# A change to a kernel

A Trainium2 kernel in raw Bass. Each change is traced through the code before it is run; then its result is given, and at the end why.

## The inputs

From the reference program:

~~~python
D_MODEL = 1024
BATCH = 1
SEQ = 512
DEPTH = 2
BRANCH_WIDTH = 512
N_BRANCHES = 3
SWA_Q_HEADS = 8
SWA_KV_HEADS = 2
SWA_GROUP = SWA_Q_HEADS // SWA_KV_HEADS
SWA_HEAD_DIM = BRANCH_WIDTH // SWA_Q_HEADS
WINDOW = 128
N_BUCKETS = 32
MAX_DISTANCE = 128
CONV_CHANNELS = BRANCH_WIDTH
CONV_WIDTH = 31
MLA_HEADS = 8
MLA_Q_RANK = 256
MLA_KV_RANK = 128
MLA_NOPE_DIM = 64
MLA_ROPE_DIM = 32
MLA_V_DIM = BRANCH_WIDTH // MLA_HEADS
ROPE_THETA = 10000.0
Q_BLOCK = 128
D_FF = 4 * D_MODEL
EPS = 1e-6
NEG_INF = -1e30
IN_SPLIT_SIZES = (
    SWA_Q_HEADS * SWA_HEAD_DIM,
    SWA_KV_HEADS * SWA_HEAD_DIM,
    SWA_KV_HEADS * SWA_HEAD_DIM,
    2 * CONV_CHANNELS,
    MLA_Q_RANK,
    MLA_KV_RANK,
    MLA_ROPE_DIM,
    N_BRANCHES * D_MODEL,
)
IN_COLS = sum(IN_SPLIT_SIZES)
IN_SPLIT_POINTS = tuple(sum(IN_SPLIT_SIZES[: i + 1]) for i in range(len(IN_SPLIT_SIZES) - 1))
GRID_W = 64
CTX_LEN = 256
F32 = jnp.float32
A_HEADS = 4
A_QK_DIM = 64
A_V_DIM = 2 * A_QK_DIM
def setup_inputs(seed=0):
    out = dict(first_inputs(seed))
    for name, value in second_inputs(seed + 1).items():
        if name != "x":
            out[name + "_2"] = value
    return out
def setup_inputs(seed=0):
    import zlib
    import numpy as np
    out = dict(_drawn_inputs(seed))
    spreads = {}
    factors = {'swa_sinks': 8.0,
     'g_q_norm': 8.0,
     'g_kv_norm': 5.289,
     'b_dw': 2.92,
     'b_conv_ln': 5.789,
     'l0_norm1_2': 4.492,
     'l0_lam_q1_2': 5.845,
     'l0_lam_k1_2': 3.059,
     'l0_lam_q2_2': 8.0,
     'l0_lam_k2_2': 8.0,
     'l0_subln_2': 5.529,
     'l0_w2_f_2': 8.0,
     'l0_w2_b_2': 8.0,
     'l0_a0_2': 8.0,
     'l0_lnx_w_2': 8.0,
     'l0_lnx_b_2': 30.43,
     'l1_norm1_2': 2.926,
     'l1_norm2_2': 3.063,
     'l1_conv_b_2': 28.349,
     'l1_a_log_f_2': 3.648,
     'l1_d_skip_2': 64.0,
     'l1_ssm_norm_2': 25.604,
     'l1_gk_b_f_2': 8.0,
     'l1_gk_b_b_2': 8.0,
     'l1_gla_norm_2': 8.0,
     'l0_norm2_2': 4.138}
    for name, (base, spread) in spreads.items():
        noise = np.random.default_rng([zlib.crc32(name.encode()), seed]).standard_normal(out[name].shape)
        drawn = base * np.exp(spread * noise) if base else spread * noise
        out[name] = __import__('jax').numpy.asarray(drawn.astype(out[name].dtype))
    for name, factor in factors.items():
        out[name] = (out[name] * factor).astype(out[name].dtype)
    return out
~~~

## The kernel

This version passes the check below. Parts that the changes do not touch are left out, as marked.

~~~python
import math
from collections import Counter
from contextlib import ExitStack
import numpy as np
import concourse.bass as bass
from concourse import mybir
F32 = mybir.dt.float32
F32R = mybir.dt.float32r
I32 = mybir.dt.int32
ALU = mybir.AluOpType
ACT = mybir.ActivationFunctionType
AX = mybir.AxisListType.X
P = 128
BANK = 512
D_MODEL, SEQ, CTX, DEPTH, D_FF = 1024, 512, 256, 2, 4096
# ... lines 16 to 20 left out
    parts, at, col = [], {}, 0
# ... lines 22 to 27 left out
        at[name] = (col, a.shape[1])
# ... lines 29 to 39 left out
        for to in (64, 96):
# ... lines 41 to 56 left out
    row, to = i[:, None] % 64, np.arange(64)[None, :]
# ... lines 58 to 84 left out
    def __init__(self, nc):
        self.nc, self.n, self.stale, self.live = nc, 0, [], []
        self.cleared = None
    def sem(self, name):
        cm = self.nc.semaphore(f"{name}_{self.n}")
        self.n += 1
        self.live.append((cm, cm.__enter__()))
        return self.live[-1][1]
# ... lines 93 to 111 left out
    def __init__(self, eng, done):
        self.eng, self.done, self.n = eng, done, 0
# ... lines 114 to 118 left out
    def __init__(self, nc, ctx):
        self.nc, self.ph, self.named = nc, Phases(nc), Counter()
        self.ps = ctx.enter_context(nc.psum_tensor("banks", [P, 8, BANK], F32))
        part = [2, KD, P]
        self.ring_at = -(-nc.sbuf_base // 32) * 32
        self.ring, (self.w_hi, self.w_lo) = self.shared(
            ctx, "weight_ring", [P, RING_FLOATS], [("weights_hi", part), ("weights_lo", part)])
        self.consts = ctx.enter_context(self.tensor("consts", [P, CONSTS.shape[1]], F32))
        self.stat = ctx.enter_context(self.tensor("stat", [P, 64], F32))
# ... lines 128 to 133 left out
        at = -(-self.nc.sbuf_base // 32) * 32
# ... lines 135 to 141 left out
        at, width = CONST_AT[name]
# ... lines 143 to 149 left out
    def __init__(self, kit, name, first, second):
        self.kit, self.sources = kit, (first, second)
        self.landed, self.held = zip(*(kit.ph.held_sem(f"{name}_landed{s}") for s in range(2)))
    def __call__(self, sp):
        part = 2 * KD * P
        raw = self.kit.ring[:, 2 * part:4 * part].rearrange("p (s k n) -> p s k n", s=2, k=KD)
# ... lines 156 to 160 left out
    def __init__(self, kit, name, tokens, in_place=None, low_place=None, fetch=None, high_place=None, row=None):
        self.fetch, self.high_place, self.row = fetch, high_place, row
        self.kit, self.name, self.tokens, self.in_place, self.x_lo = kit, name, tokens, in_place, low_place
        self.ctx = ExitStack()
    def __enter__(self):
        kit, nc, name, sem = self.kit, self.kit.nc, self.name, self.kit.ph.sem
        part = 2 * KD * P
        self.w_hi, self.w_lo = kit.w_hi, kit.w_lo
        self.raw = kit.ring[:, 2 * part:4 * part].rearrange("p (s k n) -> p s k n", s=2, k=KD)
# ... lines 170 to 238 left out
    def __init__(self, kit, name, x, gain, slots, total, row):
        self.kit, self.x, self.gain, self.slots, self.total, self.row = kit, x, gain, slots, total, row
        self.squared, self.totalled, self.summed, self.stepped, self.rooted, self.spread, self.placed = (
            kit.ph.sem(f"{name}_row_{s}") for s in
            ("squared", "totalled", "summed", "stepped", "rooted", "spread", "placed"))
        self.stat = kit.stat[:, 0:SEQ // P]
        self.bank = kit.ps[:, 7, :]
# ... lines 246 to 285 left out
    def __init__(self, kit, name, x, tokens, slots=None):
        self.kit, self.x, self.tokens, self.slots = kit, x, tokens, slots
        self.total = kit.ring[:, 8192:8192 + tokens]
        self.squared, self.gathered = (kit.ph.sem(f"{name}_{s}") for s in ("res_squared", "res_gathered"))
# ... lines 290 to 301 left out
def gemm(kit, name, weights, n_cols, rhs, tokens, evacuate, engine="scalar", following=None, settle=None, latent_only=(), row=None,
         given=False, beside=None, gather=None, **places):
    ph, ps = kit.ph, kit.ps
# ... lines 305 to 319 left out
    with Split(kit, name, tokens, row=row, **places) as split:
# ... lines 321 to 326 left out
        with ph as block:
# ... lines 328 to 364 left out
            def evacuation(eng, i, t):
                eng.wait_ge(summed, i * 4 + (t + 1))
                evacuate(eng, i * 4 + t, banks(t, i * 4 + t if latent_only else None)).then_inc(emptied, 1)
# ... lines 368 to 449 left out
    def __init__(self, kit, name, x, tokens, gain, shift, hi, lo, row, slots, gathered=True, scratch=None):
        self.kit, self.x, self.tokens, self.gain, self.shift, self.hi, self.lo = kit, x, tokens, gain, shift, hi, lo
        self.row, self.slots, self.gathered, self.scratch = row, slots, gathered, scratch
        self.blocks = tokens // P
        both = tokens != SEQ
        self.cells = [(0, CTX, 1, 0), (CTX, SEQ, CTX + 2, 1)] if both else [(0, SEQ, 2, 1)]
        self.heads = slice(0, CTX + 2, CTX + 1) if both else slice(0, 2)
        self.stat = kit.stat[:, 0:self.blocks]
        self.total = kit.ring[:, 8192:8192 + tokens] if gathered else scratch[2]
        self.x_rounded, self.x_ready, self.squared, self.totalled = (
            kit.ph.sem(f"{name}_{s}") for s in ("high", "ready", "row_squared", "row_totalled"))
        self.summed, self.stepped, self.rooted, self.spread, self.placed = (
            kit.ph.sem(f"{name}_row_{s}") for s in ("summed", "stepped", "rooted", "spread", "placed"))
    def spans(self, latent_only=False):
# ... lines 464 to 466 left out
    def pieces(self, slot, latent_only=False):
# ... lines 468 to 535 left out
        for t0, w, at, n in self.cells:
# ... lines 537 to 539 left out
    def scale(self, dve, banks, slot, latent_only=False):
# ... lines 541 to 543 left out
def affine_gemm(kit, name, weights, n_cols, affine, store, fetch, fresh=True, low=False, latent_only=(), following=None,
                settle=None, beside=None, room=4, loads=None):
    ph, ps = kit.ph, kit.ps
# ... lines 547 to 551 left out
    with Split(kit, name, affine.tokens, low_place=affine.lo, high_place=affine.hi, fetch=fetch) as split:
        summed, emptied, stored = (ph.sem(f"{name}_{s}") for s in ("summed", "emptied", "stored"))
        with ph as block:
# ... lines 555 to 585 left out
            def _(act):
# ... lines 587 to 590 left out
                def place(t):
# ... lines 592 to 594 left out
                    store(act, t, affine.pieces(t % 2, t in latent_only)).then_inc(stored, 1)
# ... lines 596 to 620 left out
            def _(dve):
                def scale(t):
# ... lines 623 to 625 left out
                    affine.scale(dve, banks(t), t % 2, t in latent_only).then_inc(emptied, 1)
# ... lines 627 to 674 left out
def norm(kit, name, x, tiles, tokens, gain, out, eps=EPS, shift=None, squares=None, group=None,
         factor=1.0, times=None, early=None, store=None, gathered=False, first=None):
    ph, ps = kit.ph, kit.ps
# ... lines 678 to 771 left out
    ph, ps = kit.ph, kit.ps
# ... lines 773 to 873 left out
def to_channels(kit, name, y_tok, blocks, out, gain=None, place=None, early=None):
    ph, ps = kit.ph, kit.ps
    turned, taken = ph.sem(f"{name}_turned"), ph.sem(f"{name}_taken")
    with ph as block:
# ... lines 878 to 891 left out
        def _(dve):
            for b in range(blocks):
                dve.wait_ge(turned, b + 1)
                src, dst = ps[:, b % 8, :].rearrange("p (c n) -> p c n", c=4), out[:, 0:4, b * P:(b + 1) * P]
# ... lines 896 to 906 left out
WINDOW, SWA_HEADS, MLA_HEADS, TAPS = 128, 8, 8, 31
BLOCKS = SEQ // P
# ... lines 909 to 914 left out
def opening(kit, d, x2, pack1_sb, pack_sb, cols, cvec, cos_sin, bias_dram, bias, stored, fetch):
    nc, ph, ps = kit.nc, kit.ph, kit.ps
# ... lines 917 to 921 left out
    with ExitStack() as ctx:
# ... lines 923 to 932 left out
        stepped, spread_out, cut, compared, made, taken, reduced, bent, rope_done, zeroed = (
            ph.sem(f"open_{s}") for s in ("stepped", "spread", "cut", "compared", "made", "taken", "reduced", "bent",
# ... lines 935 to 949 left out
        with ph as block:
            @block.sync
            def _(sp):
# ... lines 953 to 957 left out
                sp.dma_start(pack_sb[:, :], d["pack2"]).then_inc(pack_in, 16)
# ... lines 959 to 971 left out
            def _(act):
# ... lines 973 to 975 left out
                act.activation(sig[:, :], cols("c", 16), ACT.Sigmoid).then_inc(bent, 1)
# ... lines 977 to 983 left out
            def _(pe):
                pe.wait_ge(cut, 2)
                for c in range(chunks):
                    pe.wait_ge(compared, c + 1)
                    for j in range(BLOCKS):
                        x = reached[:, c % 2, j * BANK:(j + 1) * BANK]
                        own = slice(96 - 32 * j, 96 - 32 * j + P)
# ... lines 991 to 994 left out
            def _(dve):
# ... lines 996 to 1002 left out
                for b in range(BLOCKS):
                    own = slice(32 * b, 32 * b + 32)
# ... lines 1005 to 1021 left out
                dve.wait_ge(bent, 1)
# ... lines 1023 to 1041 left out
class Gates:
    def __init__(self, kit, w_in, x, row, staged, logits, ckv, kpe):
        self.w_in, self.x, self.staged, self.logits, self.ckv, self.kpe = w_in, x, staged, logits, ckv, kpe
        self.row = row
        self.held = []
        def sem(name):
            handle, entry = kit.ph.held_sem(f"gates_{name}")
            self.held.append(entry)
            return handle
        self.landed, self.stored = [sem(f"landed{s}") for s in range(2)], [sem(f"stored{s}") for s in range(3)]
        self.rounded, self.ready, self.summed, self.emptied = (
            sem(n) for n in ("rounded", "ready", "summed", "emptied"))
        part = 2 * KD * P
        self.w_hi, self.w_lo = kit.w_hi, kit.w_lo
        self.raw = kit.ring[:, 2 * part:3 * part].rearrange("p (s k n) -> p s k n", s=2, k=KD)
        self.banks = [kit.ps[:, 5 + n, :] for n in range(2)]
    def load(self, sp, n):
        if n >= GATE_TILES:
            return
        at = AT_CKV + n * P if n < 2 else AT_GATES + (n - 2) * P
        if n >= 2:
            sp.wait_ge(self.ready, n - 1)
        sp.dma_start(self.raw[:, n % 2], self.w_in[:, :, at:at + P]).then_inc(self.landed[n % 2], 16)
# ... lines 1065 to 1074 left out
    def round(self, act, n):
        if n < GATE_TILES:
# ... lines 1077 to 1079 left out
            act.activation(self.w_hi[:, n % 2], self.raw[:, n % 2], ACT.Copy).then_inc(self.rounded, 1)
# ... lines 1081 to 1123 left out
class Taps:
    def __init__(self, kit, pack, u, y):
        self.pack, self.u, self.y, self.n = pack, u, y, 0
        self.done, self.held = kit.ph.held_sem("conv_tapped")
    def __call__(self, dve, count):
        for n in range(self.n, min(self.n + count, 4 * TAPS)):
            t, c = n // 4, n % 4
            tap, src = self.pack("taps", c * TAPS + t), self.u[:, c, t:t + SEQ]
# ... lines 1132 to 1141 left out
def grouped_attention(kit, name, groups, gates, plan, taps, taps_per_group, y, opening=None, beside=None,
                      closing=None):
    ph, ps = kit.ph, kit.ps
# ... lines 1145 to 1153 left out
        at = u % 2 * 24 + 4 * k
# ... lines 1155 to 1287 left out
class WindowBeside:
    def __init__(self, kit, gates, load_bias, kpe, cos_sin, keys, gated):
        self.kit, self.gates, self.load_bias, self.kpe, self.cos_sin = kit, gates, load_bias, kpe, cos_sin
        self.keys, self.gated = keys, gated
        self.spread, self.timed, self.folded, self.placed = (
            kit.ph.sem(f"kpe_{s}") for s in ("spread", "timed", "folded", "placed"))
# ... lines 1294 to 1320 left out
    def scalar(self, act, u):
        if u == 2:
            rows = slice(64, P)
            act.wait_ge(self.folded, 1)
            act.wait_ge(self.gated, 4)
            act.activation(self.keys[rows, 0, :], self.kit.ps[rows, 7, :], ACT.Copy).then_inc(self.placed, 1)
def window_attention(kit, proj, pack, gates, taps, plan, load_bias, biased, bias, side, u, kpe, cos_sin, y):
    nc, ph, ps = kit.nc, kit.ph, kit.ps
# ... lines 1329 to 1331 left out
    padded, turned, valued, swapped, bent, gated = (
        ph.sem(f"window_{s}") for s in ("padded", "v_turned", "valued", "swapped", "bent", "gated"))
    beside = WindowBeside(kit, gates, load_bias, kpe, cos_sin, latent_keys, gated)
    no_previous = ph.sem("win_no_previous")
    def opening(block):
# ... lines 1337 to 1361 left out
        def _(act):
# ... lines 1363 to 1366 left out
            for c in range(4):
                act.activation(proj[:, N_U + 4 + c, :], proj[:, N_U + 4 + c, :], ACT.Sigmoid).then_inc(bent, 1)
# ... lines 1369 to 1371 left out
        def _(dve):
# ... lines 1373 to 1378 left out
            for c in range(4):
                dve.wait_ge(bent, c + 1)
                dve.tensor_tensor(u[:, c, TAPS - 1:], proj[:, N_U + c, :], proj[:, N_U + 4 + c, :], ALU.mult)\
                    .then_inc(gated, 1)
            dve.wait_ge(gated, 4)
            gates.dve(dve, (0, 1))
    groups = []
    for b in range(BLOCKS):
        for kv in range(2):
# ... lines 1388 to 1393 left out
            own = bias[:, b % 2, 4 * kv:4 * kv + 4, :]
# ... lines 1395 to 1411 left out
class ConvNorm:
    def __init__(self, kit, pack, y, sq):
        self.kit, self.pack, self.y, self.sq = kit, pack, y, sq
        self.stat = kit.stat[:, 0:BLOCKS]
        self.averaged, self.summed, self.centred, self.squared, self.totalled, self.stepped = (
            kit.ph.sem(f"conv_{s}") for s in ("averaged", "summed", "centred", "squared", "totalled", "stepped"))
        self.rooted, self.spread, self.normed, self.bent, self.finished = (
            kit.ph.sem(f"conv_{s}") for s in ("rooted", "spread", "normed", "bent", "finished"))
# ... lines 1420 to 1435 left out
    def act(self, act, n):
# ... lines 1437 to 1444 left out
        if n in (10, 11):
            for c in (2 * n - 20, 2 * n - 19):
                act.wait_ge(self.normed, c + 1)
                act.activation(sq[:, c, :], y[:, c, :], ACT.Sigmoid, bias=self.pack("b_ln", c)).then_inc(self.bent, 1)
    def dve(self, dve, n):
# ... lines 1450 to 1472 left out
        if n in (11, 12):
            for c in (2 * n - 22, 2 * n - 21):
                dve.wait_ge(self.bent, c + 1)
                dve.scalar_tensor_tensor(out=y[:, c, :], in0=y[:, c, :], scalar=self.pack("b_ln", c),
                                         in1=sq[:, c, :], op0=ALU.add, op1=ALU.mult).then_inc(self.finished, 1)
def latent_prepare(kit, proj, pack, gates, taps, w_q_up, w_kv_up, cos_sin, y, queries):
    nc, ph, ps = kit.nc, kit.ph, kit.ps
# ... lines 1480 to 1489 left out
    with ph as block:
        @block.sync
        def _(sp):
            for k in range(2):
                src = w_q_up[:, k, :].rearrange("p (h n) -> p h n", h=MLA_HEADS)
                sp.dma_start(w_q[:, k, :, 0:96], src).then_inc(q_landed, 16)
                sp.dma_start(w_q[:, k, :, 96:112], src[:, :, 80:96]).then_inc(q_landed, 16)
                sp.dma_start(w_q[:, k, :, 112:128], src[:, :, 64:80]).then_inc(q_landed, 16)
            src = w_kv_up.rearrange("p (h e n) -> p h e n", h=MLA_HEADS, e=2)
# ... lines 1499 to 1578 left out
        def _(dve):
# ... lines 1580 to 1583 left out
            for n in range(2):
                own = slice(n * BLOCKS, (n + 1) * BLOCKS)
# ... lines 1586 to 1630 left out
class MergeLoads:
    def __init__(self, kit, gates, w_branch, logits):
        self.gates, self.w_branch, self.logits = gates, w_branch, logits
        self.landed, held = zip(*(kit.ph.held_sem(f"merge_landed{s}") for s in range(2)))
        self.read, more = zip(*(kit.ph.held_sem(f"merge_read{s}") for s in range(3)))
        self.held = held + more
        self.raw = kit.ring[:, 2048:4096].rearrange("p (s k n) -> p s k n", s=2, k=4)
# ... lines 1638 to 1650 left out
def merge_branches(kit, ys, ys_hi, ys_lo, loads, merged, bent_slots, product, conv, following):
    nc, ph, ps = kit.nc, kit.ph, kit.ps
    w_hi, w_lo = (nc.alloc_sbuf_tensor_at(f"merge_w{n}", [P, 2, 4, P], F32R, offset=kit.ring_at + n * 4096)
                  for n in range(2))
    w_rounded, w_ready, x_rounded, x_cut, x_ready, summed, bent, timed, added = (ph.sem(f"merge_{s}") for s in (
        "w_rounded", "w_ready", "x_rounded", "x_cut", "x_ready", "summed", "bent", "timed", "added"))
    xs = [(ys[s][:, k, :], ys_hi[s][:, k, :], ys_lo[s][:, k, :]) for s in MERGE_ORDER for k in range(4)]
    def raw(n):
# ... lines 1659 to 1664 left out
    with ph as block:
        @block.sync
        def _(sp):
# ... lines 1668 to 1670 left out
            for n in range(3, MERGE_UNITS):
                sp.wait_ge(bent, n - 2)
# ... lines 1673 to 1698 left out
        def _(act):
            def weights(n):
                if n < MERGE_UNITS:
# ... lines 1702 to 1704 left out
                    act.activation(w_hi[:, n % 2], raw(n), ACT.Copy).then_inc(w_rounded, 1)
            def round_x(i):
                if i >= 8:
                    act.wait_ge(conv.finished, i - 7)
# ... lines 1709 to 1720 left out
            for n in range(MERGE_UNITS):
# ... lines 1722 to 1725 left out
                act.activation(bent_slots[:, n % 3, :], loads.slots[:, n % 3, :], ACT.Sigmoid).then_inc(bent, 1)
# ... lines 1727 to 1732 left out
        def _(dve):
# ... lines 1734 to 1745 left out
            for n in range(MERGE_UNITS):
                s, t = n // KD, n % KD
                weights(n + 2)
                dve.wait_ge(bent, n + 1)
# ... lines 1750 to 1765 left out
        at = PACK1_AT[name] + n
        return pack1_sb[:, layer, at:at + width]
    return pack
def first_block(kit, x, d, bias_dram, bias_stored, logits, cos_sin, pack1_sb, pack2_sb, cvec, mods, fetch, after):
    nc, ph = kit.nc, kit.ph
    with ExitStack() as ctx:
# ... lines 1772 to 1778 left out
        for layer in range(DEPTH):
# ... lines 1780 to 1784 left out
            with ExitStack() as mixing:
# ... lines 1786 to 1792 left out
                with ExitStack() as attending:
# ... lines 1794 to 1809 left out
                    def following(sp):
# ... lines 1811 to 1826 left out
                with ExitStack() as merging:
                    merged = mb("merged", [P, KD, SEQ], F32, merging)
                    with ExitStack() as weighing:
                        slots = mb("gate_logits", [P, 3, SEQ], F32, weighing)
                        bent = mb("gate", [P, 3, SEQ], F32, weighing)
# ... lines 1832 to 1836 left out
                        conv = ConvNorm(kit, pack, ys[1], mb("conv_squares", [P, 4, SEQ], F32, weighing))
# ... lines 1838 to 1844 left out
                    gemm(kit, "mix_out", w_out, D_MODEL, merged[:, :, :], SEQ, add_to_x, engine="vector", fetch=fetch,
                         following=up_fetch)
# ... lines 1847 to 1855 left out
def mlp(kit, name, w_up, w_down, h, tokens, add_to_x, fetch, beside=None, gain=None, gather=None, affine=None,
        following=None):
    nc, ph, ps = kit.nc, kit.ph, kit.ps
# ... lines 1859 to 1867 left out
    with Split(kit, name, tokens, fetch=fetch, **places) as split, ExitStack() as ctx:
# ... lines 1869 to 2054 left out
W = CTX + 1 + SEQ
WS = CTX + 2 + SEQ
# ... lines 2057 to 2068 left out
class Steps:
    def __init__(self, done, *names):
        self.done, self.names, self.i = done, names, None
# ... lines 2072 to 2079 left out
class Modulation:
    def __init__(self, kit, ctx, weights, biases, cvec, mods):
        self.kit, self.weights, self.biases, self.cvec, self.mods = kit, weights, biases, cvec, mods
        self.chunks = ctx.enter_context(kit.tensor("mod_chunks", [P, 2, 2, 2048], F32))
        self.landed, held = zip(*(kit.ph.held_sem(f"mod_landed{s}") for s in range(2)))
        self.used, more = kit.ph.held_sem("mod_used")
        self.held = held + (more,)
# ... lines 2087 to 2101 left out
    def finish(self):
        kit, ph, ps = self.kit, self.kit.ph, self.kit.ps
# ... lines 2104 to 2106 left out
        with ph as block:
# ... lines 2108 to 2119 left out
            def _(dve):
                for i in range(3):
                    dve.wait_ge(turned, i + 1)
                    for n in range(2):
                        src = ps[:, i, :].rearrange("p (b j e) -> p j b e", b=4, j=4)[:, :, :, n]
# ... lines 2125 to 2127 left out
class Gains:
    def __init__(self, kit, name, mods, gains, g1, g2):
        self.mods, self.gains, self.by_norm = mods, gains, ((g1, 8), (g2, 32))
        self.stepped = kit.ph.sem(f"{name}_stepped")
    def __call__(self, dve):
        for m, (g, at) in enumerate(self.by_norm):
# ... lines 2134 to 2138 left out
def diff_attention(kit, affine, pack2, w_in, axial_dram, y, fetch, following):
    nc, ph, ps = kit.nc, kit.ph, kit.ps
    blocks = T2 // P
    with ExitStack() as ctx:
# ... lines 2143 to 2160 left out
        with ph as block:
# ... lines 2162 to 2188 left out
            def _(dve):
                dve.wait_ge(loaded, 16)
                at = PACK2_AT["lam"]
                cols = pack2(slice(at, at + 4))
                dve.tensor_tensor(lam[:, 0:2], cols[:, 0:3:2], cols[:, 1:4:2], ALU.mult).then_inc(lam_stepped, 1)
# ... lines 2194 to 2266 left out
def rwkv_prepare(kit, f, w_dram, pack2, cum, kk, b_neg, small_cols, squares, aside, kept):
    nc, ph, ps = kit.nc, kit.ph, kit.ps
    ring = kit.ring
    tmp = ring[:, 0:W]
# ... lines 2271 to 2278 left out
        at = PACK2_AT[name] + c
        return pack2(slice(at, at + 1))
    loaded, bent, summed, taken, squared, ksummed, stepped, rooted, ones_less, inverted, spread, set_aside = (
# ... lines 2282 to 2285 left out
    with ph as block:
# ... lines 2287 to 2327 left out
        def _(act):
            act.activation(f[0:64, RW_WA, 1:1 + W], f[0:64, RW_WA, 1:1 + W], ACT.Tanh).then_inc(bent, 1)
            act.activation(mixed(RW_G), mixed(RW_G), ACT.Sigmoid)
            for c in range(4):
                act.wait_ge(ones_less, c + 1)
                act.activation(squares[:, c, :], kk[:, c, :], ACT.Square).then_inc(bent, 1)
# ... lines 2334 to 2345 left out
        def _(pe):
            spin(kit, pe, 7, 5)
            pe.wait_ge(loaded, 48)
            pe.wait_ge(bent, 1)
            n = 0
            for c in range(4):
# ... lines 2352 to 2360 left out
                pe.wait_ge(bent, c + 2)
# ... lines 2362 to 2368 left out
            for c in range(4):
                if c == 3:
                    pe.wait_ge(scaled, 1)
                for b in range(len(blocks)):
                    s = 0 if b * P < CTX else 1
                    to = b * P - s * CTX
                    own = 2 * (c * len(blocks) + b)
# ... lines 2376 to 2380 left out
def rwkv_scan(kit, f, cum, kk, b_neg, y_out, decays, small, spare):
    nc, ph, ps = kit.nc, kit.ph, kit.ps
# ... lines 2383 to 2404 left out
    for d, t in enumerate(dirs):
# ... lines 2406 to 2410 left out
        t.own = t.decay[:, :, 1:65] if t.fwd else t.decay[:, :, 0:64]
        t.before = t.decay[:, :, 0:64] if t.fwd else t.decay[:, :, 1:65]
# ... lines 2413 to 2421 left out
        t.grown, t.bent, t.rest_bent = ph.sem("scan_grown"), ph.sem("scan_bent"), ph.sem("scan_rest_bent")
# ... lines 2423 to 2442 left out
    def run(engine, step):
        own = [(on, name, l, period) for period in range(-1, turns + 1) for on, name, l in order]
# ... lines 2445 to 2451 left out
        n, at, i = (first, 0, turn) if turn < first else (turns - first, CTX + 1, turn - first)
        return i * 64 + at if t.fwd else i * -64 + (at + 64 * (n - 1))
    with ph as block:
        @block.tensor
        def _(pe):
# ... lines 2457 to 2534 left out
            def step(t, name, l, i):
# ... lines 2536 to 2546 left out
                elif name == "cross" and there(i + 1):
                    kr = t.kr[(i + 1) % 2]
                    pe.wait_ge(t.bent, i + 2)
# ... lines 2550 to 2617 left out
        def _(dve):
            def step(t, name, l, i):
# ... lines 2620 to 2626 left out
                elif name == "bend" and there(i + 1):
# ... lines 2628 to 2634 left out
                    dve.tensor_tensor(t.kb[:, :, 64:P], b_neg[:, :, at:at + 64], t.grow, ALU.mult).then_inc(t.bent, 1)
# ... lines 2636 to 2664 left out
def rwkv_finish(kit, f, g2_dram, pack2, y_f, y_b, scratch, following, aside, kept):
    nc, ph, ps = kit.nc, kit.ph, kit.ps
    g2 = kit.ring[:, 0:512]
    spans, blocks = spans_of(T2), T2 // P
    tmp, sq, centred = scratch
# ... lines 2670 to 2673 left out
        at = PACK2_AT[name] + c
# ... lines 2675 to 2681 left out
    widened, spread, gated, scaled, shifted, ended, restored = (
        ph.sem(f"fin_{s}") for s in ("widened", "spread", "gated", "scaled", "shifted", "ended", "restored"))
    with ph as block:
# ... lines 2685 to 2695 left out
        def _(dve):
# ... lines 2697 to 2725 left out
            for c in range(4):
# ... lines 2727 to 2733 left out
                dve.scalar_tensor_tensor(out=centred[:, c, :], in0=centred[:, c, :], scalar=col("lnx_b", c),
                                         in1=tmp[:, c, :], op0=ALU.add, op1=ALU.add).then_inc(shifted, 1)
                dve.wait_ge(shifted, c + 1)
                dve.wait_ge(gated, c + 1)
# ... lines 2738 to 2754 left out
        def _(pe):
            for c in range(4):
# ... lines 2757 to 2766 left out
                for n, (t0, w) in enumerate(spans):
                    mm = pe.matmul(ps[:, 4 * (c % 2) + 2 + n, 0:w], kit.const("head_ones"), tmp[:, c, t0:t0 + w],
# ... lines 2769 to 2779 left out
            for c in range(4):
# ... lines 2781 to 2784 left out
                    n = 0 if b * P < CTX else 1
                    at = b * P - spans[n][0]
                    mm = pe.matmul(ps[:, 4 * (c % 2) + n, at:at + P], wide[:, c, b * P:(b + 1) * P],
                                   kit.const("ident"), start=True, stop=True)
                mm.then_inc(spread, 1)
                pe.wait_ge(ended, 4 + (c - 1) if c >= 2 else 4)
                for n, (t0, w) in enumerate(spans):
                    mm = pe.matmul(ps[:, 4 * (c % 2) + 2 + n, 0:w], g2[:, c * P:(c + 1) * P],
                                   tokens(f[:, RW_G, :], n), start=True, stop=True)
                mm.then_inc(gated, 1)
SSM_Z, SSM_X, SSM_B, SSM_C = 0, 4, 8, 10
# ... lines 2796 to 2801 stand in the diff
    def cols(self, name, at):
        at += PACK2_AT[name]
        return self.pack2(slice(at, at + 1))
    def __call__(self, dve, _, tile):
        if tile == 0:
            for at in (0, 2 + CTX, WS + 2):
                ins = dve.memset(self.raw[:, SSM_X:, at:at + 2], 0.0)
            ins.then_inc(self.padded, 1)
# ... lines 2810 to 2826 stand in the diff
        self.x2, self.raw = x2, raw
    def segment(self, d, n):
        if n < 2:
            first = 4 * d + 2 * n
            return self.x2[:, first:first + 2, 0:self.SEGMENT]
        return self.raw[:, 8 + 2 * d:10 + 2 * d, 0:self.SEGMENT]
    def at(self, d, first, width):
        n, first = divmod(first, self.SEGMENT)
        return self.segment(d, n)[:, :, first:first + width]
# ... lines 2836 to 2843 stand in the diff
        self.tmps = (kit.ring[:, at:at + WS], tmp)
        sums = kit.ring[:, at + WS + 16:at + WS + 16 + 16 * self.CHUNKS]
        self.sums = sums.rearrange("p (c n) -> p c n", n=16)
        self.low = slice(GD_ROW, GD_ROW + 16)
        whole = [raw[:, 8 + n, 256:768] for n in range(4)] + [self.tmps[0][:, 0:512], tmp[:, 0:512]]
        self.soft = [w.rearrange("p (q n) -> p q n", q=2) for w in whole]
        self.resets = tmp[:, 512:768]
        self.summed, self.stepped, self.softened, self.bent, self.gated, self.z_bent, self.z_gated = (
            kit.ph.sem(f"ssm_{s}") for s in ("summed", "stepped", "softened", "bent", "gated", "z_bent", "z_gated"))
        self.soft_steps = kit.ph.sem("ssm_soft_steps")
        self.up_loaded, self.logits, self.logits_taken, self.logged, self.swept, self.sweeps = (
            kit.ph.sem(f"gla_{s}") for s in ("up_loaded", "logits", "logits_taken", "logged", "swept", "sweeps"))
    def cols(self, name, n, c=0):
        at = PACK2_AT[name] + c
        return self.pack2(slice(at, at + n))
    def z(self, c):
        return self.raw[:, SSM_Z + c, 2 + CTX + 2:2 + CTX + 2 + SEQ]
    def start(self, c):
        return CTX + 2 if c >= 6 else 0
    def loads(self, sp):
        for d in range(2):
            sp.dma_start(self.raw[self.low, d, 0:256], self.gk_up[d]).then_inc(self.up_loaded, 16)
    def tensor(self, pe, tile):
        if tile == 0:
            rows = slice(DT_ROW, DT_ROW + 16)
            for c in range(self.CHUNKS):
# ... lines 2870 to 2879 stand in the diff
            for q in range(2):
                mm = pe.matmul(self.kit.ps[:, 6 + g % 2, q * 256:(q + 1) * 256], self.raw[self.low, d, q * P:(q + 1) * P],
                               self.gd[self.low, n * 256:(n + 1) * 256], start=True, stop=True)
            mm.then_inc(self.logits, 1)
    def scalar_first(self, act):
        for c in range(4):
            act.activation(self.gate[:, c, :], self.z(c), ACT.Sigmoid).then_inc(self.z_bent, 1)
        self.chain = Chain(act, self.soft_steps)
    def scalar_free(self, act, tile):
# ... lines 2889 to 2903 stand in the diff
            for q in range(2):
# ... lines 2905 to 2914 stand in the diff
                act.wait_ge(self.stepped, 1)
# ... lines 2916 to 2927 stand in the diff
        dve.wait_ge(self.summed, 1)
        dve.tensor_tensor(self.sums, logits, over(self.cols("dt_bias", 16), self.CHUNKS), ALU.add)\
            .then_inc(self.stepped, 1)
        for c in range(4):
# ... lines 2932 to 2937 stand in the diff
                own = slice(self.start(c), WS)
                dve.tensor_tensor(self.conv[:, c, own], self.conv[:, c, own], self.tmps[c % 2][:, own], ALU.mult)\
                    .then_inc(self.gated, 1)
        if tile == 5:
            self.steps = Chain(dve, self.sweeps)
# ... lines 2943 to 2948 stand in the diff
        for g in self.SWEPT_AT.get(tile, ()):
            self.sweep(dve, g)
    def sweep(self, dve, g):
        d, n = self.GROUPS[g]
        logs, soft = self.logs.segment(d, n), self.soft[g]
        dve.wait_ge(self.logged, g + 1)
        self.steps(dve.scalar_tensor_tensor(out=logs, in0=logs, scalar=0.0, in1=soft, op0=ALU.min, op1=ALU.subtract))
        for q in range(2):
            out = logs if d == 0 else soft
            ins = dve.tensor_tensor_scan(out[:, q, :], self.resets, logs[:, q, :], 0.0, ALU.mult, ALU.add)
        if d == 1:
            self.steps(ins)
            self.steps(dve.tensor_tensor(logs, logs, soft, ALU.subtract))
            parts, totals = (x.rearrange("p q (n t) -> p q n t", t=64) for x in (logs, soft))
            ins = dve.tensor_tensor(parts, parts, totals[:, :, :, 63:64].broadcast_to([P, 2, 4, 64]), ALU.add)
        ins.then_inc(self.swept, 1)
def ssm_branch(kit, h_flat, affine, raw, pack2, w_in, y, gd, fetch, gla_fetch, gk_up, logs):
    nc, ph, ps = kit.nc, kit.ph, kit.ps
    ring = kit.ring
    chunks = T2 // P
    def col(name, c):
        at = PACK2_AT[name] + c
        return pack2(slice(at, at + 1))
    with ExitStack() as ctx:
        def sb(name, shape, dtype=F32, stack=ctx):
            return stack.enter_context(kit.tensor(name, shape, dtype))
        conv = sb("ssm_conv", [P, 8, WS])
        dt = sb("ssm_dt", [P, chunks, 16])
        rate = ring[:, 8192 + WS:8192 + WS + 16]
        gate = y[:, 4:8, :]
        with ExitStack() as projecting:
            x_hi = sb("odd_x_hi", [P, KD, T2 + 2], F32R, projecting)
            heads = sb("ssm_project_heads", [P, 2, CTX + 2], F32, projecting)
            normed = affine(x_hi, heads)
            tmp = sb("ssm_tmp", [P, WS], F32, projecting)
            flat = raw[:, :, :].rearrange("p k n -> p (k n)")
            width = WS + 4
            def store(act, j, pieces):
                for t0, w, product, moved in pieces:
                    at = j * width + (2 + t0 + (2 if t0 >= CTX else 0))
                    out = gd[:, t0:t0 + w] if j == 12 else flat[:, at:at + w]
                    ins = act.activation(out, product, ACT.Identity, bias=moved)
                return ins
            def store_gla(act, j, pieces):
# ... lines 2993 to 3001 stand in the diff
        state = sb("ssm_state", [P, 2, 512])
        la = sb("ssm_log_decay", [P, chunks, 16])
        work = ExitStack()
        with work:
            def wb(name, shape):
                return work.enter_context(kit.tensor(name, shape, F32))
            lmat = h_flat[:, 0:2048].rearrange("p (d h n) -> p d h n", d=2, h=8)
            inter = h_flat[:, 2048:2048 + 1024].rearrange("p (d n) -> p d n", d=2)
            b_tok = wb("b_tok", [P, 2, 4, P])
            xdt, xw = wb("xdt", [P, 2, 512]), wb("xw", [P, 2, 512])
            minus_cum, grown, end_decay, w_end = (wb(n, [P, 2, 8]) for n in ("ssm_minus_cum", "ssm_grown", "ssm_ends", "ssm_w"))
# ... lines 3013 to 3034 left out
            with ph as block:
                @block.tensor
                def _(pe):
                    def turn(u):
# ... lines 3039 to 3042 left out
                        for q in range(4):
                            pe.transpose(ps[:, 0, q * P:(q + 1) * P], conv[:, q, at:at + P], kit.const("ident"))
                        for g in range(2):
                            mm = pe.transpose(ps[:, 1, g * P:(g + 1) * P], conv[:, 4 + g, at:at + P], kit.const("ident"))
                        for g in range(2 if latent else 0):
                            mm = pe.matmul(ps[:, 1, (2 + g) * P:(3 + g) * P], conv[:, 4 + g, at:at + P],
                                           conv[:, 6 + g, at:at + P], start=True, stop=True)
                        mm.then_inc(turned, 1)
                    def sums(u):
                        _, d, c, at, latent = at_step(u)
                        own = slice(8 * d, 8 * d + 8)
# ... lines 3054 to 3063 left out
                        for n, part in enumerate((la_hi, la_lo)):
                            mm = pe.matmul(ps[:, 2, 0:8], masks[:, d, :], part[:, c, own], start=(n == 0), stop=(n == 1))
                        for n, part in enumerate(() if latent else (la_hi, la_lo)):
                            mm = pe.matmul(ps[:, 2, 8:16], masks[:, 2, :], part[:, c, own], start=(n == 0), stop=(n == 1))
# ... lines 3068 to 3073 left out
                    def outputs(u):
# ... lines 3075 to 3078 left out
                        for g in range(2 if latent else 0):
                            pe.matmul(ps[:, 6, g * 256:(g + 1) * 256], conv[:, 6 + g, at:at + P],
# ... lines 3081 to 3097 left out
                def _(act):
# ... lines 3099 to 3105 left out
                    for u in range(len(steps)):
# ... lines 3107 to 3119 left out
                        if latent:
                            for hd in range(8):
                                bent = act.activation(lmat[:, d, hd, :], wide[:, hd, :], ACT.Exp,
                                                      bias=minus_cum[:, d, hd:hd + 1])
                            bent.then_inc(l_bent, 1)
                @block.vector
                def _(dve):
# ... lines 3127 to 3129 left out
                    def prepare(u):
                        _, d, c, at, latent = at_step(u)
                        own = slice(8 * d, 8 * d + 8)
# ... lines 3133 to 3190 left out
        gated = ph.sem("ssm_y_gated")
        with ph as block:
            @block.vector
            def _(dve):
                for c in range(4):
                    dve.tensor_tensor(y[:, c, 0:SEQ], y[:, c, 0:SEQ], gate[:, c, :], ALU.mult).then_inc(gated, 1)
# ... lines 3197 to 3203 left out
def gla_branch(kit, proj, pack2, logs, y, following):
    nc, ph, ps = kit.nc, kit.ph, kit.ps
    ring = kit.ring
    def cols(name, n, c=0):
        at = PACK2_AT[name] + c
        return pack2(slice(at, at + n))
    with ExitStack() as ctx:
# ... lines 3211 to 3410 left out
        bent = ph.sem("gla_bent")
        with ph as block:
# ... lines 3413 to 3416 left out
            def _(dve):
                for c in range(4):
                    dve.tensor_tensor(y[:, 4 + c, 0:SEQ], y[:, 4 + c, 0:SEQ], y_back[:, c, :], ALU.add)
                for c in range(4):
                    dve.wait_ge(bent, c + 1)
                    dve.tensor_tensor(proj[:, GLA_G + c, CTX:], proj[:, GLA_G + c, CTX:], half[:, c, :], ALU.mult)
            @block.scalar
            def _(act):
                for c in range(4):
                    act.activation(half[:, c, :], proj[:, GLA_G + c, CTX:], ACT.Sigmoid).then_inc(bent, 1)
# ... lines 3427 to 3429 left out
def second_block(kit, x2, d, pack_sb, cols, mods_of, fetch):
    nc, ph = kit.nc, kit.ph
    with ExitStack() as ctx:
# ... lines 3433 to 3438 left out
        def pack2(columns):
# ... lines 3440 to 3464 left out
        with kit.tensor("mixed", [P, 8, T2], F32) as y_t:
# ... lines 3466 to 3471 left out
            with ExitStack() as rw:
# ... lines 3473 to 3489 left out
                def shift_tokens(dve, i, t):
                    j = i * 4 + t
                    row = f[:, bass.ds(j, 1), :].rearrange("p a n -> p (a n)")
                    own = row[:, 1:1 + W]
# ... lines 3494 to 3533 left out
        with kit.tensor("mixed1", [P, 8, SEQ], F32) as y_t:
            y = y_t[:, :, :]
            room = y_t[:, 0:4, :].rearrange("p k n -> p (k n)")
            with kit.tensor("gate_low", [P, T2], F32) as gd, kit.tensor("odd_proj", [P, 12, WS + 4], F32) as raw:
                gla_fetch = first_weights(kit, "gla_project", w_in[:, :, AT_GLA:])
# ... lines 3539 to 3542 left out
                logs = GateSums(x2, raw)
# ... lines 3544 to 3558 left out
def build(nc, d):
    with ExitStack() as ctx:
        kit = Kit(nc, ctx)
# ... lines 3562 to 3565 left out
        pack_sb, cvec, mods = sb("pack2", [P, PACK2_WIDTH]), sb("cvec", [P, KD, 32]), sb("mods", [P, 2, 48, 2])
        bias_dram = nc.dram_tensor("window_bias_dram", (BLOCKS, SWA_HEADS, P, 2 * P), F32, kind="Internal").ap()
        logits = nc.dram_tensor("gate_logits_dram", (3 * KD, P, SEQ), F32, kind="Internal").ap()
        def cols(name, n, c=0):
            at = PACK2_AT[name] + c
            return pack_sb[:, at:at + n]
# ... lines 3572 to 3658 left out
~~~

## The check

Each version is built for the chip and then run in the instruction-level simulator with its race detector on. The run must end, and the outputs must be finite and agree with the reference within bounds. A version can fail by a data race, a semaphore race, a deadlock, NaN or inf, wrong values, a read of memory that it has not written, or a refusal by the build. The simulator fills memory that was never written with NaN and refuses most reads of bytes that still belong to an earlier tile.

## Change 1, to the kernel above

~~~diff
--- before.py
+++ after.py
@@ -2796,6 +2796,7 @@
 HIDDEN = 2.0 ** 100
 SSM_COLS, AT_GLA, DT_ROW, GD_ROW = 1664, 1664, 0, 32
 class Convolution:
+    HERE = 6
     def __init__(self, kit, pack2, raw, conv):
         self.raw, self.conv, self.pack2 = raw, conv, pack2
         self.padded, self.tapped = (kit.ph.sem(f"ssm_{s}") for s in ("padded", "tapped"))
@@ -2810,17 +2811,19 @@
         c = tile - SSM_X
         if c == 0:
             dve.wait_ge(self.padded, 1)
-        if 0 <= c < 8:
-            at = CTX + 2 if c >= 6 else 0
-            out = self.conv[:, c, at:]
-            for n in range(5):
-                src, tap = self.raw[:, tile, n + at:n + WS], self.cols("conv_w", c * 5 + n)
-                if n == 0:
-                    op = dve.tensor_scalar(out, src, tap, self.cols("conv_b", c), ALU.mult, ALU.add)
-                else:
-                    dve.wait_ge(self.tapped, 5 * c + n)
-                    op = dve.scalar_tensor_tensor(out=out, in0=src, scalar=tap, in1=out, op0=ALU.mult, op1=ALU.add)
-                op.then_inc(self.tapped, 1)
+        if 0 <= c < self.HERE:
+            self.channel(dve, c)
+    def channel(self, dve, c):
+        at = CTX + 2 if c >= self.HERE else 0
+        out = self.conv[:, c, at:]
+        for n in range(5):
+            src, tap = self.raw[:, SSM_X + c, n + at:n + WS], self.cols("conv_w", c * 5 + n)
+            if n == 0:
+                op = dve.tensor_scalar(out, src, tap, self.cols("conv_b", c), ALU.mult, ALU.add)
+            else:
+                dve.wait_ge(self.tapped, 5 * c + n)
+                op = dve.scalar_tensor_tensor(out=out, in0=src, scalar=tap, in1=out, op0=ALU.mult, op1=ALU.add)
+            op.then_inc(self.tapped, 1)
 class GateSums:
     SEGMENT, EACH = 256, T2 // 256
     def __init__(self, x2, raw):
@@ -2836,8 +2839,11 @@
 class BesideGla:
     CHUNKS = T2 // P
     GROUPS = [(1, 0), (1, 1), (1, 2), (0, 0), (0, 1), (0, 2)]
-    SWEPT_AT = {5: (0, 1), 6: (2,), 7: (3, 4), 8: (5,)}
-    def __init__(self, kit, pack2, raw, conv, dt, gd, gate, tmp, rate, gk_up, logs):
+    ASKED_AT = {2: (0, 1), 4: (2, 3), 6: (4, 5)}
+    BENT_AT = {4: (0, 1, 2), 6: (3, 4, 5)}
+    SWEPT_AT = {6: (0, 1), 7: (2,), 8: (3, 4), 9: (5,)}
+    def __init__(self, kit, pack2, raw, conv, convolution, dt, gd, gate, tmp, rate, gk_up, logs):
+        self.convolution = convolution
         self.kit, self.pack2, self.raw, self.conv, self.dt, self.gd, self.gate = kit, pack2, raw, conv, dt, gd, gate
         self.rate, self.gk_up, self.logs = rate, gk_up, logs
         at = 8192
@@ -2870,10 +2876,10 @@
                 mm = pe.matmul(self.kit.ps[:, 7, c * 16:(c + 1) * 16], self.gd[rows, c * P:(c + 1) * P],
                                self.kit.const("ident", rows)[:, rows], start=True, stop=True)
             mm.then_inc(self.summed, 1)
-        if tile == 3:
+        if tile == 2:
             pe.wait_ge(self.stepped, 1)
             pe.wait_ge(self.up_loaded, 32)
-        for g in {3: (0, 1), 4: (2,), 5: (3, 4), 6: (5,)}.get(tile, ()):
+        for g in self.ASKED_AT.get(tile, ()):
             d, n = self.GROUPS[g]
             if g >= 2:
                 pe.wait_ge(self.logits_taken, g - 1)
@@ -2889,15 +2895,9 @@
         if tile < 4:
             act.wait_ge(self.z_gated, tile + 1)
         if tile >= 8:
-            act.wait_ge(self.swept, 3 if tile < 11 else 4)
+            act.wait_ge(self.swept, tile - 7)
     def scalar(self, act, tile):
-        if tile < 4:
-            for c in (2 * tile, 2 * tile + 1):
-                if c >= 2:
-                    act.wait_ge(self.gated, c - 1)
-                own = slice(self.start(c), WS)
-                act.activation(self.tmps[c % 2][:, own], self.conv[:, c, own], ACT.Sigmoid).then_inc(self.bent, 1)
-        for g in {3: (0, 1), 4: (2,), 5: (3, 4), 6: (5,)}.get(tile, ()):
+        for g in self.ASKED_AT.get(tile, ()):
             d, n = self.GROUPS[g]
             logs = self.logs.segment(d, n)
             act.wait_ge(self.logits, g + 1)
@@ -2905,10 +2905,20 @@
                 ins = act.activation(logs[:, q, :], self.kit.ps[:, 6 + g % 2, q * 256:(q + 1) * 256], ACT.Identity,
                                      bias=self.cols("gk_b", 1, 2 * d + q))
             ins.then_inc(self.logits_taken, 1)
+        if tile < 4:
+            for c in (2 * tile, 2 * tile + 1):
+                if c >= 2:
+                    act.wait_ge(self.gated, c - 1)
+                if c >= self.convolution.HERE:
+                    act.wait_ge(self.convolution.tapped, 5 * c + 5)
+                own = slice(self.start(c), WS)
+                act.activation(self.tmps[c % 2][:, own], self.conv[:, c, own], ACT.Sigmoid).then_inc(self.bent, 1)
+        for g in self.ASKED_AT.get(tile, ()):
+            d, n = self.GROUPS[g]
             act.wait_ge(self.logits_taken, g + 1)
             if g >= 4:
                 act.wait_ge(self.gated, 8)
-            self.chain(act.activation(self.soft[g], logs, ACT.Abs))
+            self.chain(act.activation(self.soft[g], self.logs.segment(d, n), ACT.Abs))
         if tile in (4, 6):
             dt = self.dt[:, :, :]
             if tile == 4:
@@ -2916,12 +2926,11 @@
                 self.chain(act.activation(dt, self.sums, ACT.Abs))
                 act.activation(dt, dt, ACT.Exp, scale=-1.0)
                 act.activation(self.rate, self.cols("a_log", 16), ACT.Exp)
-            three = range(3) if tile == 4 else range(3, 6)
-            for g in three:
+            for g in self.BENT_AT[tile]:
                 self.chain(act.activation(self.soft[g], self.soft[g], ACT.Exp, scale=-1.0))
             if tile == 4:
                 act.activation(dt, dt, ACT.Ln, bias=1.0).then_inc(self.softened, 1)
-            for g in three:
+            for g in self.BENT_AT[tile]:
                 act.activation(self.soft[g], self.soft[g], ACT.Ln, bias=1.0).then_inc(self.logged, 1)
     def vector_first(self, dve):
         logits = self.kit.ps[:, 7, 0:16 * self.CHUNKS].rearrange("p (c n) -> p c n", n=16)
@@ -2932,6 +2941,8 @@
             dve.wait_ge(self.z_bent, c + 1)
             dve.tensor_tensor(self.gate[:, c, :], self.gate[:, c, :], self.z(c), ALU.mult).then_inc(self.z_gated, 1)
     def vector(self, dve, tile):
+        if tile < 2:
+            self.convolution.channel(dve, self.convolution.HERE + tile)
         if 1 <= tile <= 4:
             for c in (2 * tile - 2, 2 * tile - 1):
                 dve.wait_ge(self.bent, c + 1)
@@ -2943,6 +2954,7 @@
             dve.wait_ge(self.gated, 8)
             self.steps(dve.memset(self.resets, 1.0))
             self.steps(dve.memset(self.resets.rearrange("p (n t) -> p n t", t=64)[:, :, 0:1], 0.0))
+        if tile == 6:
             dve.wait_ge(self.softened, 1)
             dve.scalar_tensor_tensor(out=self.dt[:, :, :], in0=self.sums, scalar=0.0, in1=self.dt[:, :, :],
                                      op0=ALU.max, op1=ALU.add)
@@ -2993,9 +3005,10 @@
                 for t0, w, product, moved in pieces:
                     ins = act.activation(raw[:, j, t0:t0 + w], product, ACT.Identity, bias=moved)
                 return ins
+            convolution = Convolution(kit, pack2, raw, conv)
             affine_gemm(kit, "ssm_project", w_in, SSM_COLS, normed, store, fetch,
-                        latent_only=(0, 1, 2, 3, 10, 11), following=gla_fetch, settle=Convolution(kit, pack2, raw, conv))
-            preparing = BesideGla(kit, pack2, raw, conv, dt, gd, gate, tmp[:, :], rate, gk_up, logs)
+                        latent_only=(0, 1, 2, 3, 10, 11), following=gla_fetch, settle=convolution)
+            preparing = BesideGla(kit, pack2, raw, conv, convolution, dt, gd, gate, tmp[:, :], rate, gk_up, logs)
             affine_gemm(kit, "gla_project", w_in[:, :, AT_GLA:], 1536, normed, store_gla, gla_fetch, fresh=False,
                         latent_only=(0, 1, 8, 9, 10, 11), beside=preparing, room=3, loads=preparing.loads)
         y_tok = sb("ssm_y", [P, SEQ // P, 512])
~~~

### Trace

1. The diff, in order.
- `Convolution` gains `HERE = 6`. `__call__` taps channels 0 to 5, and `channel` holds the five-tap loop, with semaphore `tapped`.
- `BesideGla` gains `ASKED_AT`, `BENT_AT`, a later `SWEPT_AT` and a `convolution` argument.
- `tensor`: the first logits move from tile 3 to tile 2, in banks 6 and 7.
- `scalar_free`: the `swept` wait becomes `tile - 7`.
- `scalar`: the bias copies come before the sigmoids. Channels 6 and 7 wait on `tapped`. `soft[g]` is made from the segment named afresh.
- `vector`: tiles 0 and 1 call `channel` for 6 and 7. The `softened` work moves to tile 6.
- `ssm_branch`: one `Convolution` object is built before `ssm_project` and is also given to `gla_project`.

2. Data of the moved channels. Channel 6 reads `self.raw[:, 10, n + 258:n + WS]` and channel 7 reads slot 11. With WS = 770 the last tap ends at column 774, which is the width WS + 4. `store` wrote these slots in `ssm_project`, whose block is over before `gla_project` opens its own. The padding memsets cover columns 0:2, 258:260 and 772:774 of the slots from `SSM_X` up. Tap, bias and output addresses for c = 6 and 7 match the old ones. No unwritten byte appears here.

3. Could slots 10 and 11 be overwritten while the taps read them? `soft[2]` and `soft[3]` are slots 10 and 11, columns 256:768, and `logs.segment(1, 2)` is slots 10:12, columns 0:256. Group 2 is asked at tile 4. At tile 3 ACT has passed `wait_ge(self.convolution.tapped, 40)` for channel 7. All of ACT's later writes sit behind that wait in the ACT queue, and DVE's sweep of group 2 waits for ACT's `logged`. Tile 2 touches `soft[0]` and `soft[1]`, slots 8 and 9, whose channels 4 and 5 were tapped in `ssm_project`. This is ordered, provided the wait can be met.

4. Logits at the new tiles. Tile 2 fills banks 6 and 7 for g = 0 and 1, after `stepped` 1, so the sums in bank 7 have been read. At tile 4, g = 2 waits `logits_taken` 1 and g = 3 waits 2. At tile 6, g = 4 waits 3 and g = 5 waits 4. ACT takes both copies of a pair before its Abs operations, and each copy signals. For g = 4 the Abs waits `gated` 8, which DVE gives at tile 4. Each bank's next matmul has its reader behind it.

5. Bending and sweeps. At tile 4, groups 0 to 2 are bent after their Abs, and at tile 6 groups 3 to 5. The Abs of group 3 also lands at tile 4, before tile 6. DVE sweeps 0 and 1 at tile 6, 2 at 7, 3 and 4 at 8, and 5 at 9. Logs 1 to 3 come from ACT tile 4 and 4 to 6 from ACT tile 6. The dt work at tile 6 waits `softened`, signalled at tile 4. DVE is no longer asked for it one tile early.

6. Is `swept >= tile - 7` enough? Tile 8 stores to slot 8, columns 256:768, which is `soft[0]`, after sweep 1 of the count. Tile 9 waits 2 for `soft[1]`, tile 10 waits 3 for `soft[2]`, and tile 11 waits 4 for `soft[3]`. Group 3 is swept at DVE tile 8, and its `logs` lie in `x2`. The stores for tiles 8 to 11 are latent only, so columns 0:256 survive. No cycle shows in the printed lines.

7. ACT tables and operands: the functions are those already in use, and the new calls add no PSUM reader on a barred engine. The moved `channel` is a VectorE operation on SBUF. This closes.

8. The count on `tapped`. In `ssm_project` channels 0 to 5 give 6 × 5 = 30 increments. In `gla_project`, channel 6 issues tap 0 without a wait and then runs `dve.wait_ge(self.tapped, 5 * 6 + 1)`, which is 31. So the value 30 must survive from one gemm's block to the next. Does it?

9. The semaphore is made by `self.padded, self.tapped = (kit.ph.sem(f"ssm_{s}") ...)`. `Phases.sem` appends it to `self.live`, and the object also carries `self.stale` and `self.cleared`. The body of the block's entry and exit is left out. The printed users show two kinds. Everything whose count crosses a block uses `held_sem` and keeps the entry for release: `Taps.done` ("conv_tapped", the same pattern of taps spread over phases), `Gates`, `MergeLoads`, `Modulation`, and the `landed` pair of the prefetch. Semaphores from plain `ph.sem` are made afresh for the block that follows. `tapped` was of the second kind, correctly, while all eight channels finished inside `ssm_project`.

10. Now the object is made before `affine_gemm(kit, "ssm_project", ...)`, so `tapped` is live for that block and is retired with it: it goes from `live` to `stale` and is cleared. In `gla_project` it restarts at 0. Tap 0 of channel 6 makes it 1, and the wait for 31 has no further source, since DVE itself is the only incrementer. DVE stops at tile 0 of the beside work. ACT at tile 3 waits `tapped` 35 or more, and the scales behind DVE never come, so PE and ACT stop too.

11. The exact moment of the clear is unseen. If another engine clears during the following block, the increment and the clear are also unordered, and the detector could name a semaphore race first. If the handle has been given to a new semaphore, counts would mix as well. In each form the 30 counted in `ssm_project` is lost.

12. Weighing. The data order in steps 2 to 7 holds. The deciding fault is the plain phase semaphore `tapped` carried across a block with an absolute count of 31 to 40. With the clear done, the wait can never be met on any schedule, so a hang is forecast. A semaphore race over the clear is the close alternative, and a pass would need plain semaphores to keep their value, which the existence of `held_sem` speaks against.

Verdict before the run: it deadlocks (chance of passing: 10 in 100).

### Result

The version failed with a semaphore race.

~~~text
SemaphoreRace: DVE (I-31584) increments semaphore 179:ssm_tapped_521 from 0 to 1 but is not ordered after Pool (I-30758), which cleared it: on hardware the increment may land before that and be discarded.
~~~

## Trying a fix

Steps 9 to 11 found this fault. Pool's I-30758 clears `ssm_tapped_521` (semaphore 179), and DVE's I-31584, likely tap 0 of channel 6, raises it from 0 to 1 unordered. `gla_project` needs its own phase semaphore, with counts starting again at channel 6.

~~~diff
--- before.py
+++ after.py
@@ -2822,5 +2822,5 @@
                 op = dve.tensor_scalar(out, src, tap, self.cols("conv_b", c), ALU.mult, ALU.add)
             else:
-                dve.wait_ge(self.tapped, 5 * c + n)
+                dve.wait_ge(self.tapped, 5 * (c % self.HERE) + n)
                 op = dve.scalar_tensor_tensor(out=out, in0=src, scalar=tap, in1=out, op0=ALU.mult, op1=ALU.add)
             op.then_inc(self.tapped, 1)
@@ -2845,4 +2845,5 @@
     def __init__(self, kit, pack2, raw, conv, convolution, dt, gd, gate, tmp, rate, gk_up, logs):
         self.convolution = convolution
+        convolution.tapped = kit.ph.sem("ssm_tapped_late")
         self.kit, self.pack2, self.raw, self.conv, self.dt, self.gd, self.gate = kit, pack2, raw, conv, dt, gd, gate
         self.rate, self.gk_up, self.logs = rate, gk_up, logs
@@ -2911,5 +2912,5 @@
                     act.wait_ge(self.gated, c - 1)
                 if c >= self.convolution.HERE:
-                    act.wait_ge(self.convolution.tapped, 5 * c + 5)
+                    act.wait_ge(self.convolution.tapped, 5 * (c % self.convolution.HERE) + 5)
                 own = slice(self.start(c), WS)
                 act.activation(self.tmps[c % 2][:, own], self.conv[:, c, own], ACT.Sigmoid).then_inc(self.bent, 1)
~~~

`BesideGla` is built after `ssm_project`, so the new semaphore belongs to the `gla_project` phase like its others. Channels 0 to 5 keep their counts; channel 6 counts 1 to 5 and channel 7 counts 6 to 10, and ACT waits for 5 and 10. One more semaphore is used. A hidden fault in the moved logits or sweeps remains the main risk, though their printed waits recount correctly. Chance of passing: 84 in 100.

The patched version passed the check.

The run confirms that a fresh phase semaphore with counts from 5 × 0 + 1 for channel 6 removes the race and that the new schedules of logits and sweeps pass with it; the patched version was not run on a chip. The patch cures the fault and gives up no overlap and no part of the change. The printed lines show no other place to mend. The lines of `Phases` that clear a plain semaphore are left out. So it is inferred that the clear belongs to its handling of them, and that a semaphore made after `ssm_project` belongs to the `gla_project` phase.

## Why change 1 failed

The deciding rule is the message's: an increment meant to count after a clear must be ordered after that clear, or on hardware it may land before it and be discarded. Before the change all eight channels were tapped inside `ssm_project`, so no count had to cross into a later block.

A chip could be harmed too. With the 30 wiped, two channels give at most 10, and `dve.wait_ge(self.tapped, 5 * c + n)` asks for 31 first. That hang was not run.

The trace in hindsight. Steps 8 to 11 reached the cause, and step 11 named this race; the ranking in step 12 was wrong. It said "With the clear done, the wait can never be met on any schedule, so a hang is forecast" and put the race second. That took the clear to be complete and ordered before DVE's work, which no step had established.

The printed order inside `channel` would have settled the ranking once the clear is taken as unordered, which step 11 allowed and the left-out body of `Phases` does not show. At `n == 0`, `tensor_scalar` is issued with no wait on `tapped`, and its increment precedes the wait for 31. The unordered increment is therefore met before the impossible wait. Step 10 noted "Tap 0 of channel 6 makes it 1" and step 11 raised the order of that increment and the clear, but step 12 did not put the two together.

The data, bank and sweep accounting in steps 2 to 7 is consistent with the patched version, which keeps those schedules and passed.

To carry over. When work moves to a later block but keeps a per-block semaphore, check whether its first increment is ordered after the clear, before checking whether its absolute count can be reached. An unordered increment that precedes the impossible wait on its queue is reported first.
